# A change to a kernel

A Trainium2 kernel in Tile. Each change is traced through the code before it is run; then its result is given, and at the end why.

## The inputs

From the reference program:

~~~python
D_MODEL = 1024
BATCH = 1
SEQ = 256
DEPTH = 1
N_META = 16
DN_HEADS = 4
DN_HEAD_DIM = 128
DN_WIDTH = DN_HEADS * DN_HEAD_DIM
DN_CONV = 4
DN_CHUNK = 64
SB_HEADS = 8
SB_HEAD_DIM = 64
SB_WIDTH = SB_HEADS * SB_HEAD_DIM
SB_BLOCK = 128
N_BRANCH = 2
IN_COLS = 4 * DN_WIDTH + 2 * DN_HEADS + 3 * SB_WIDTH + N_BRANCH * D_MODEL
SPLIT_POINTS = [3 * DN_WIDTH, 4 * DN_WIDTH, 4 * DN_WIDTH + DN_HEADS, 4 * DN_WIDTH + 2 * DN_HEADS,
                4 * DN_WIDTH + 2 * DN_HEADS + 3 * SB_WIDTH]
COL_DN_V0 = 2 * DN_WIDTH
COL_SB_V0 = 4 * DN_WIDTH + 2 * DN_HEADS + 2 * SB_WIDTH
N_GROUPS = 4
EXPERTS_PER_GROUP = 8
TOP_K_IN_GROUP = 2
EXPERT_FF = 256
DEEPNORM_ALPHA = (2.0 * DEPTH) ** 0.25
DEEPNORM_BETA = (8.0 * DEPTH) ** -0.25
LN_EPS = 1e-5
RMS_EPS = 1e-6
kernel_name = "hybrid_gdn_stickbreak_hiermoe_block"
~~~

The reference program's inputs, by name, type and shape:

~~~text
x: float32 [1, 256, 1024]
meta_tokens: float32 [16, 1024]
ln_emb_g: float32 [1024]
ln_emb_b: float32 [1024]
w_in: float32 [1, 1024, 5640]
b_gate: float32 [1, 2, 1024]
dn_conv_w: float32 [1, 4, 1536]
dn_a_log: float32 [1, 4]
dn_dt_bias: float32 [1, 4]
dn_norm_g: float32 [1, 128]
w_branch_dn: float32 [1, 512, 1024]
w_branch_sb: float32 [1, 512, 1024]
w_out: float32 [1, 1024, 1024]
ln1_g: float32 [1, 1024]
ln1_b: float32 [1, 1024]
router_group_w: float32 [1, 1024, 4]
router_group_b: float32 [1, 4]
router_expert_w: float32 [1, 4, 1024, 8]
router_expert_b: float32 [1, 4, 8]
expert_w_gate: float32 [1, 4, 8, 1024, 256]
expert_w_up: float32 [1, 4, 8, 1024, 256]
expert_w_down: float32 [1, 4, 8, 256, 1024]
ln2_g: float32 [1, 1024]
ln2_b: float32 [1, 1024]
~~~

## The kernel

This version passes the check below. Parts that the changes do not touch are left out, as marked.

~~~python
from contextlib import ExitStack
import concourse.bass as bass
import concourse.tile as tile
from concourse import mybir
from concourse._compat import with_exitstack
F32 = mybir.dt.float32
F32R = mybir.dt.float32r
BF16 = mybir.dt.bfloat16
I32 = mybir.dt.int32
U32 = mybir.dt.uint32
AF = mybir.ActivationFunctionType
ALU = mybir.AluOpType
AX = mybir.AxisListType
PSUM = bass.MemoryType.PSUM
P = 128
D = 1024
KT = 8
NM = 16
NT = 256
L = NM + NT
HD = 4
HS = 8
NG = 4
EG = 8
# ... lines 25 to 30 stand in the diff
WB = 3
WR = 3
DVE_SUB = (6, 8, 10)
NW1 = 10
POOL_SUB = (1, 3)
POOL_ADD = ()
RT_AT = 2
XR_AT = (0, 6)
NW2 = 12
LN_EPS = 1e-5
RMS_EPS = 1e-6
ALPHA = 2.0 ** 0.25
NEG = -1.0e30
def f32(ap):
    return ap.bitcast(F32)
def bc(ap, shape):
    return ap.broadcast_to(shape)
def weave(fill, *chains):
    done = [0.0] * len(chains)
    live = [True] * len(chains)
    for _ in fill:
        for i, (g, n) in enumerate(chains):
            done[i] += n
            while live[i] and done[i] >= 1.0:
                done[i] -= 1.0
                live[i] = next(g, "end") != "end"
def drain(g):
    for _ in g:
        pass
@with_exitstack
def block_kernel(ctx: ExitStack, tc: tile.TileContext, io, out, dbg=None):
    nc = tc.nc
    V, A, G, T, S = nc.vector, nc.scalar, nc.gpsimd, nc.tensor, nc.sync
    ctx.enter_context(tc.manual_schedule(engines={mybir.EngineType.Pool}))
    A.preload_act_table_set("silu_and_others")
    const = ctx.enter_context(tc.tile_pool(name="const", bufs=1))
    psp_cm = tc.tile_pool(name="psp", bufs=1, space=PSUM)
    psp = psp_cm.__enter__()
    PB = {"acc": 2, "gd": 3, "sb": 3}
    def ps(tag, name):
        return psp.tile([P, 512], F32, tag=tag, bufs=PB[tag], name=name)
    def v4(t):
        return t.rearrange("p (h t) -> p h t", h=HD)
    late_cm = tc.tile_pool(name="late", bufs=1)
    lt = ctx.enter_context(late_cm)
    rg = ctx.enter_context(tc.tile_pool(name="rg", bufs=1, reuse_waits="tile"))
    br_cm = tc.tile_pool(name="br", bufs=1)
# ... lines 78 to 81 left out
    glp = ctx.enter_context(tc.tile_pool(name="glp", bufs=1, side="right", reuse_waits="tile"))
    x0_cm = tc.tile_pool(name="x0", bufs=1)
    x0 = x0_cm.__enter__()
    hx = pools["hx"].tile([P, 2048], F32, name="h1", tag="rd", bufs=1).rearrange("p (t d) -> p t d", t=2)
# ... lines 86 to 108 left out
    G.affine_select(ident, ident, pattern=[[-1, P]], compare_op=ALU.not_equal, fill=1.0, base=0, channel_multiplier=1)
    one1 = const.tile([P, 1], F32, name="one1")
    V.memset(one1, 1.0)
    half = ht.tile([P, HD], F32, name="half")
    V.memset(half, 0.5)
# ... lines 114 to 117 left out
    G.affine_select(le, le, pattern=[[1, P]], compare_op=ALU.is_ge, fill=0.0, base=0, channel_multiplier=-1)
    gt = ht.tile([P, P], F32, name="gt")
    G.memset(gt, 1.0)
    G.affine_select(gt, gt, pattern=[[-1, P]], compare_op=ALU.is_gt, fill=0.0, base=0, channel_multiplier=1)
    ones = ht.tile([P, P], F32, name="ones")
    G.memset(ones, 1.0)
    def same(t, b, n):
        t = t.rearrange("p (r j) -> p r j", j=b)
        G.affine_select(t, t, pattern=[[-b, n // b], [0, b]], compare_op=ALU.is_ge, fill=0.0, base=0, channel_multiplier=1)
        G.affine_select(t, t, pattern=[[b, n // b], [0, b]], compare_op=ALU.is_ge, fill=0.0, base=b - 1, channel_multiplier=-1)
# ... lines 128 to 158 left out
    A.copy(cols, ptr[:, :NROW])
# ... lines 160 to 166 left out
    for k in range(KT):
        pt = ps("gd" if k % 2 else "sb", f"pt{k}")
        for xa, n, c0 in ((xt[0], P, NM), (xm, NM, 0), (xt[1], P, NM + P)):
            T.transpose(pt[:, c0:c0 + n], xa[:n, k * P:(k + 1) * P], ident[:n, :n])
# ... lines 171 to 174 left out
        else:
            V.tensor_scalar(hf, pt[:, :L], gcol(k), bcol(k), op0=ALU.mult, op1=ALU.add)
            A.copy(hTh[:, k, :], hf)
        V.tensor_sub(hTl[:, k, :], hf, f32(hTh[:, k, :]))
    x0_cm.__exit__(None, None, None)
    gs_cm = tc.tile_pool(name="gs", bufs=1, reuse_waits="tile")
    mx = gs_cm.__enter__()
    wring = []
    def load_split(src, name, pool=None, bufs=WB, sub=None):
        a, b = src.shape[1:]
        wring.append(name)
        raw = lt.tile([P, 1024], F32, name=f"wr_{name}", tag=f"wr{len(wring) % WR}").rearrange("p (a b) -> p a b", a=a)
        both = (pool or rg).tile([P, 2048], F32R, name=f"ws_{name}", tag="rd", bufs=bufs)
        wh, wl = (both[:, i * 1024:(i + 1) * 1024].rearrange("p (a b) -> p a b", a=a) for i in range(2))
        S.dma_start(raw, src)
        A.copy(wh, raw)
        (sub or V).tensor_sub(wl, raw, f32(wh))
        return wh, wl
    def mm3(pt, lh, ll, rh, rl, first, last):
        T.matmul(pt, lh, rh, start=first, stop=False)
        T.matmul(pt, lh, rl, start=False, stop=False)
        T.matmul(pt, ll, rh, start=False, stop=last)
    w_in = io["w_in"].rearrange("(k p) c -> p k c", p=P)
    todo, split = [], []
    def columns(c0, n, n0, use):
        todo.extend((c0 + j * P, n0, use, j) for j in range(n // P))
# ... lines 201 to 218 left out
    idb = const.tile([P, P], BF16, name="idb")
# ... lines 220 to 224 left out
    def masks():
        G.memset(hsel, 1.0)
        G.affine_select(hsel, hsel, pattern=[[-16, HD]], compare_op=ALU.is_ge, fill=0.0, base=0, channel_multiplier=1)
        G.affine_select(hsel, hsel, pattern=[[16, HD]], compare_op=ALU.is_ge, fill=0.0, base=15, channel_multiplier=-1)
# ... lines 229 to 233 left out
        G.tensor_copy(idb, ident)
        G.tensor_scalar(negu, gt, NEG, None, op0=ALU.mult)
# ... lines 236 to 238 left out
        for b, m in off.items():
            v, o = (t.rearrange("p (r c j) -> p r c j", c=2, j=b // 2) for t in (m, ones))
            G.affine_select(v, o, pattern=[[b, P // b], [256, 2], [0, b // 2]], compare_op=ALU.is_ge, fill=0.0, base=b // 2 - 1 - 256, channel_multiplier=-1)
            if b < P:
                G.affine_select(v, v, pattern=[[-b, P // b], [0, 2], [0, b // 2]], compare_op=ALU.is_ge, fill=0.0, base=0, channel_multiplier=1)
# ... lines 244 to 246 left out
        G.affine_select(n2, n2, pattern=[[-1, P]], compare_op=ALU.not_equal, fill=1.0, base=0, channel_multiplier=1)
# ... lines 248 to 260 left out
    zT = mx.tile([P, 4, NT], F32, name="zT")
# ... lines 262 to 264 left out
    odT = [br.tile([P, HD, NT], F32R, name=f"od{n}") for n in "hl"]
    sqT = mx.tile([P, 4, NT], F32, name="sqT")
# ... lines 267 to 271 left out
    osT = [br.tile([P, 4, NT], F32R, name=f"os{n}") for n in "hl"]
# ... lines 273 to 276 left out
    def sq_use(pt, j):
        A.copy(sqT[:, j, :], pt[:, NM:L])
    def sk_use(pt, j):
        A.copy(skT[:, j, :], pt[:, :L])
    def sv_use(pt, j):
        t = mx.tile([P, L], F32, name=f"svT{j}", tag="svT", bufs=2)
        A.copy(t, pt[:, :L])
        pt2 = ps("sb", f"psv{j}")
        for i, (n, c0) in enumerate(((P, NM), (P, NM + P), (NM, 0))):
            T.transpose(pt2[:n, i * P:(i + 1) * P], t[:, c0:c0 + n], ident)
        cs = slice(j * P, (j + 1) * P)
        for i in range(2):
            A.copy(sv[i][:, cs], pt2[:, i * P:(i + 1) * P])
            A.copy(svm[i][32 * i:32 * i + NM, cs], pt2[:NM, 2 * P:3 * P])
    gate = br.tile([P, 16, NT], F32, name="gate")
# ... lines 292 to 313 left out
    baT = mx.tile([8, 64 + NT], F32, name="baT")
    A.copy(baT[:, 64:], pba[:8, NM:L])
    A.copy(baT[:, :64].rearrange("p (h t) -> p h t", h=HD), bc(pba[:8, None, :NM], [8, HD, NM]))
# ... lines 317 to 326 left out
    V.tensor_add(aa[:, :8].rearrange("p (c h) -> p c h", c=2), pb2[:, :, 4:], bc(dtb[:, None, :], [P, 2, HD]))
# ... lines 328 to 330 left out
    V.tensor_mul(jm, jm, bc(hsel[:, None, :], [64, 2, HD]))
    V.tensor_reduce(bb[:64, 8:9], jm[:, 0, :], axis=AX.X, op=ALU.add)
    V.tensor_reduce(aa[:64, 8:9], jm[:, 1, :], axis=AX.X, op=ALU.add)
# ... lines 334 to 341 left out
    def gating():
# ... lines 343 to 345 left out
        V.tensor_copy(xin[:, 2, :8].rearrange("p (c h) -> p c h", c=2), bc(alog[:, None, :], [P, 2, HD]))
# ... lines 347 to 349 left out
        V.tensor_reduce(xin[:64, 2, 8:9], je, axis=AX.X, op=ALU.add)
# ... lines 351 to 364 left out
        V.scalar_tensor_tensor(poly, poly, 1.0, zz, op0=ALU.add, op1=ALU.mult)
        V.tensor_scalar_mul(poly, poly, 2.0)
        V.scalar_tensor_tensor(poly, aa, 0.0, poly, op0=ALU.max, op1=ALU.add)
# ... lines 368 to 376 left out
    def invert(n, nh, mtf, name, box):
        bufs = 1 if n == 64 else 2
        def pst(nm):
            return ps("gd", f"{nm}{name}")[:n, :nh * n].rearrange("p (h t) -> p h t", h=nh)
        def level(b):
            mb = mx.tile([n, nh, n], F32R, name=f"mb{b}{name}", tag=f"mb{n}", bufs=2 * bufs)
            G.tensor_tensor(mb, mtf, bc(off[b][:n, None, :n], [n, nh, n]), op=ALU.mult)
# ... lines 384 to 386 left out
        V.tensor_mul(pT, mtf, bc(n2[:n, None, :n], [n, nh, n]))
# ... lines 388 to 390 left out
        A.copy(pN, p0)
# ... lines 392 to 394 left out
        while b <= top:
# ... lines 396 to 400 left out
            A.copy(xo, px)
            py = pst(f"y{b}")
            for h in range(nh):
                T.matmul(py[:, h, :], pT[:, h, :], xo[:, h, :], start=True, stop=True)
# ... lines 405 to 407 left out
            V.tensor_sub(pN, f32(pN), py)
# ... lines 409 to 416 left out
        V.tensor_sub(xo, bc(ident[:n, None, :n], [n, nh, n]), pe_)
# ... lines 418 to 427 left out
    def meta(box):
# ... lines 429 to 437 left out
        G.tensor_tensor(vsm, ssm, half[:64, :1], op=ALU.pow)
# ... lines 439 to 445 left out
        V.tensor_scalar(coef4, hsel, coefm, None, op0=ALU.mult)
# ... lines 447 to 472 left out
        A.copy(vpm, pv[:64, :P])
# ... lines 474 to 477 left out
        A.copy(St.rearrange("p h t -> p (h t)"), pS)
        box.append(St)
        yield
    def local(c, box):
        tok = slice(NM + c * P, NM + (c + 1) * P)
        Aall = mx.tile([P, HD, P], F32, name=f"Aall{c}", tag="gtmp", bufs=2)
        gc = gg[:, 4 * c:4 * c + 4]
        V.tensor_mul(Aall, bc(gt[:, None, :], [P, HD, P]), bc(gc[:, :, None], [P, HD, P]))
        pD = v4(ps("gd", f"pD{c}"))
        for h in range(HD):
            T.matmul(pD[:, h, :], Aall[:, h, :], le, start=True, stop=False)
            T.matmul(pD[:, h, :], idb, negu, start=False, stop=True)
# ... lines 490 to 492 left out
        V.tensor_mul(Es, E, bc(lt_[:, None, :], [P, HD, P]))
# ... lines 494 to 501 left out
        if c == 0:
            kd = mx.tile([P, HD, P], F32, name=f"kd{c}")
            V.tensor_mul(kd, pk, bc(esuf(c)[:, :, None], [P, HD, P]))
# ... lines 505 to 509 left out
        G.tensor_tensor(vs, ssk[:, :HD], half[:, :HD], op=ALU.pow)
# ... lines 511 to 517 left out
        V.tensor_add(mtf, mtf, bc(ident[:, None, :], [P, HD, P]))
# ... lines 519 to 529 left out
        V.tensor_scalar(rq, rq, RMS_EPS, float(P), op0=ALU.add, op1=ALU.mult)
        G.tensor_tensor(rq, rq, mhalf, op=ALU.pow)
# ... lines 532 to 536 left out
        V.tensor_mul(vsc, pv, bc(vs[:, :, None], [P, HD, P]))
# ... lines 538 to 543 left out
    def scan_state(c, st, box):
        kd, rq, s, tT, vsc, QL = box[0]
        St = st[-1]
        tok = slice(NM + c * P, NM + (c + 1) * P)
# ... lines 548 to 557 left out
        V.tensor_mul(vt, pvp, bc(s[:, :, None], [P, HD, P]))
# ... lines 559 to 584 left out
        G.tensor_tensor(sso, sso, mhalf, op=ALU.pow)
# ... lines 586 to 592 left out
        of = mx.tile([P, HD, P], F32, name=f"of{c}", tag="gtmp", bufs=2)
        V.tensor_mul(of, poT, zT[:, :, c * P:(c + 1) * P])
        A.copy(odT[0][:, :, c * P:(c + 1) * P], of)
# ... lines 596 to 600 left out
        live = [a, b]
# ... lines 602 to 614 left out
    def stick_breaking():
        for j in range(4):
            po = ps("sb", f"po{j}")
            for e in range(2):
                h = 2 * j + e
                r = slice(64 * e, 64 * e + 64)
                pz = ps("sb", f"pz{h}")
                for c, (c0, n) in enumerate(((0, N0), (N0, N1))):
                    T.matmul(pz[:, c0:c0 + n], sqT[r, j, c * P:(c + 1) * P], skT[r, j, :n], start=True, stop=False)
                    T.matmul(pz[:, c0 + n - P:c0 + n], idb, negm, start=False, stop=True)
# ... lines 625 to 628 left out
                for c0, n in ((0, N0), (N0, N1)):
                    k_ = kp[:, c0:c0 + n][:, ::-1]
                    V.tensor_tensor_scan(k_, k_, bc(one1, [P, n]), 1.0, op0=ALU.mult, op1=ALU.mult)
                    V.tensor_mul(sg[:, c0 + NM:c0 + n - 1], sg[:, c0 + NM:c0 + n - 1], kp[:, c0 + NM + 1:c0 + n])
# ... lines 633 to 637 left out
                for i, c0 in enumerate((NM, N0 + NM, N0 + NM + P)):
                    T.transpose(pw[:, i * P:(i + 1) * P], sg[:, c0:c0 + P], ident)
                T.transpose(pw[:64, 3 * P:4 * P], wm, ident)
                wT = mx.tile([P, 3, P], F32, name=f"wT{h}", tag="wT", bufs=2)
                A.copy(wT.rearrange("p a b -> p (a b)"), pw[:, :3 * P])
                wTm = mx.tile([64, P], F32, name=f"wTm{h}", tag="wTm", bufs=2)
                V.tensor_copy(wTm, pw[:64, 3 * P:4 * P])
                hc = slice(64 * h, 64 * h + 64)
                T.matmul(po[r, :P], sv[0][:, hc], wT[:, 0, :], start=True, stop=False)
                T.matmul(po[r, :P], svm[0][:, hc], wTm, start=False, stop=True)
                T.matmul(po[r, P:NT], sv[0][:, hc], wT[:, 1, :], start=True, stop=False)
                T.matmul(po[r, P:NT], sv[1][:, hc], wT[:, 2, :], start=False, stop=False)
                T.matmul(po[r, P:NT], svm[1][:, hc], wTm, start=False, stop=True)
                yield
            osf = mx.tile([P, NT], F32, name=f"osf{j}", tag="osf", bufs=2)
            A.copy(osf, po[:, :NT])
            A.copy(osT[0][:, j, :], osf)
# ... lines 655 to 657 left out
    def parameter_rows():
# ... lines 659 to 664 left out
        for i in (0, 32):
            G.affine_select(self_, self_, pattern=[[-1, 24]], compare_op=ALU.not_equal, fill=1.0, base=-i, channel_multiplier=1)
        for i, v in ((40, ALPHA), (32, 1.0), (8, ALPHA)):
            G.affine_select(asc, asc, pattern=[[0, 1]], compare_op=ALU.is_ge, fill=v, base=-i, channel_multiplier=1)
        for i, nm in enumerate(("ln1_g", "ln1_b", "ln2_g", "ln2_b", "ln_emb_g", "ln_emb_b")):
            for r in (0, 32):
                S.dma_start(lnr[r + 4 * i:r + 4 * i + 4, :], io[nm].rearrange("(n c) -> n c", n=4))
        V.tensor_scalar(lnr, lnr, asc, None, op0=ALU.mult)
        A.copy(sel, self_)
        A.copy(RB[:24], lnr[:24])
        A.copy(lnh[32:], lnr[32:])
        V.tensor_sub(RB[32:], lnr[32:], f32(lnh[32:]))
    def row(pt, i, n, start, stop):
        for q in range(2):
            c = 4 * i + 2 * n + q
            T.matmul(pt[:, q * NT:(q + 1) * NT], bc(sel[:, c:c + 1], [56, P]), RB, start=start, stop=stop)
# ... lines 681 to 687 left out
    wr = glp.tile([P, 512], F32, name="wr", tag="gl", bufs=1)[:, :KT * (NG + NE)].rearrange("p (k c) -> p k c", k=KT)
    S.dma_start(wr[:, :, :NG], io["router_group_w"].rearrange("(k p) c -> p k c", p=P))
    for g in range(NG):
        S.dma_start(wr[:, :, NG + g * EG:NG + (g + 1) * EG], io["router_expert_w"][g].rearrange("(k p) e -> p k e", p=P))
# ... lines 692 to 698 left out
    raw = {}
# ... lines 700 to 702 left out
    taken = {"gu": 0, "rd": 0}
    def unit(tag, name):
        order = gu_order if tag == "gu" else dn_order
        k = order[taken[tag] % len(order)]
        taken[tag] += 1
        return pools[k].tile([P, 4096 if tag == "gu" else 2048], F32, name=name, tag=tag, bufs=order.count(k))
    def load_gu(*es):
        for e in es:
            if e < NE:
                raw[e] = [unit("gu", f"gu{e}").rearrange("p (a k f) -> p a k f", a=2, k=KT), None]
                for a_, nm in enumerate(("expert_w_gate", "expert_w_up")):
                    S.dma_start(raw[e][0][:, a_], io[nm][e].rearrange("(p k) f -> p k f", k=KT))
    def load_dn(*es):
        for e in es:
            if e < NE:
                raw[e][1] = unit("rd", f"dn{e}").rearrange("p (r d) -> p r d", r=2)
                S.dma_start(raw[e][1], io["expert_w_down"][e].rearrange("(p r) d -> p r d", r=2))
# ... lines 720 to 722 left out
    mgT = [tl.tile([P, KT, NT], F32R, name=f"mg{n}") for n in "hl"]
# ... lines 724 to 743 left out
    def router():
# ... lines 745 to 751 left out
        A.copy(ln1c, plc[:, :2 * KT])
        for i, (o, c) in enumerate(((wrb, KT), (wr, 0))):
            G.tensor_tensor(o, wr, bc(ln1c[:, c:c + KT][:, :, None], [P, KT, NG + NE]), op=ALU.mult)
            V.tensor_reduce(wrk[:, i, :], o.rearrange("p k c -> p c k"), axis=AX.X, op=ALU.add)
        pws = ps("gd", "pws")[:, :2 * (NG + NE)].rearrange("p (i c) -> p i c", i=2)
        T.matmul(pws, bc(one1, [P, P]), wrk, start=True, stop=True)
        V.tensor_add(bias, bias, pws[:, 0, :])
        V.tensor_copy(wsum, pws[:, 1, :])
    def residual(n):
        for i, op in ((4, ALU.mult), (5, ALU.add)):
            pt = ps("gd", f"pem{i}{n}")
            row(pt, i, n, True, True)
            gb = tl.tile([P, 512], F32, name=f"gb{i}{n}", tag="gbr", bufs=2)
            A.copy(gb, pt)
# ... lines 766 to 768 left out
    for f in range(0, KT, 2):
        ws = [(weights(f), odT), (weights(f + 1), osT)]
        for j in range(2):
            cs = slice(j * P, (j + 1) * P)
            pts = []
            for b, ((wh, wl), o_) in enumerate(ws):
                pt = ps("acc" if b else "sb", f"pbr{f + j}_{b}")
                for k in range(4):
                    mm3(pt[:, :NT], wh[:, k, cs], wl[:, k, cs], o_[0][:, k, :], o_[1][:, k, :], k == 0, k == 3)
                pts.append(pt)
            t0 = tl.tile([P, NT], F32, name=f"m0{f + j}", tag="m0", bufs=2)
            t1 = tl.tile([P, NT], F32, name=f"m1{f + j}", tag="m1", bufs=2)
            V.tensor_mul(t0, pts[0][:, :NT], gate[:, f + j, :])
            V.tensor_mul(t1, pts[1][:, :NT], gate[:, 8 + f + j, :])
            (G if f + j in POOL_ADD else V).tensor_tensor(t0, t0, t1, op=ALU.add)
            A.copy(mgT[0][:, f + j, :], t0)
# ... lines 785 to 790 left out
    xn_cm = tc.tile_pool(name="xn", bufs=1, reuse_waits="tile")
    xn = ctx.enter_context(xn_cm)
# ... lines 793 to 796 left out
    hv = [h1[t].rearrange("p (q k) -> p k q", k=KT) for t in range(2)]
    st1 = [keep.tile([P, 2, 6], F32, name=f"st1{i}") for i in range(2)]
    xnh, xnl = [], []
    spill = nc.dram_tensor("spill", (NT, D), F32).ap()
    def logits_half(t, n):
        pt = ps("sb", f"h1T{t}{n}")
# ... lines 803 to 805 left out
        for i, cp in enumerate((V.tensor_copy, A.copy)):
            cp(h1T[:, 2 * i:2 * i + 2, :], pt[:, i * NT:(i + 1) * NT].rearrange("p (k t) -> p k t", k=2))
        plg = plgs[t]
        for k in range(4):
            T.matmul(plg, h1T[:, k, :], wr[:, 4 * n + k, :], start=n + k == 0, stop=n == 1 and k == 3)
    def scale_residual(t):
        G.tensor_tensor(h1[t], h1[t], g1s, op=ALU.mult)
    def logits(t, pool):
# ... lines 814 to 823 left out
        A.activation(h1[t], h1[t], AF.Identity, bias=nmr, scale=r)
        for l_, n in ((xnh, "h"), (xnl, "l")):
            l_.append(pool.tile([P, 1024], F32R, name=f"xn{n}{t}", tag=f"xn{t}{n}").rearrange("p (k q) -> p k q", k=KT))
        A.dma_start(spill[t * P:(t + 1) * P, :], h1[t])
        A.copy(xnh[t], hv[t])
        G.tensor_sub(xnl[t], hv[t], f32(xnh[t]))
    desc = keep.tile([P, EG], F32, name="desc")
    G.iota(desc, [[-1, EG]], base=EG, channel_multiplier=0, allow_small_or_imprecise_dtypes=True)
# ... lines 832 to 834 left out
    def route(t):
        def s_(name, n=NG * EG):
            return keep.tile([P, n], F32, name=f"{name}{t}", tag=f"r{name}", bufs=1)
        gl, el = lg[:, t, :NG], lg[:, t, NG:].rearrange("p (g e) -> p g e", g=NG)
        v3 = lambda x: x.rearrange("p (g e) -> p g e", g=NG)
        d3 = bc(desc[:, None, :], [P, NG, EG])
        x3 = lambda m: bc(m[:, :, None], [P, NG, EG])
        V.tensor_reduce(gm[:, t, :], gl, axis=AX.X, op=ALU.max)
        a, b, og = s_("ga", NG), s_("gb", 1), s_("go", NG)
        V.scalar_tensor_tensor(a, gl, gm[:, t, :], desc[:, :NG], op0=ALU.is_equal, op1=ALU.mult)
        V.tensor_reduce(b, a, axis=AX.X, op=ALU.max)
        V.tensor_scalar(og, a, b, None, op0=ALU.is_equal)
        x, ms = el, []
        for i in range(2):
            m, a, b, o = s_(f"m{i}", NG), s_("a"), s_("b", NG), s_("o")
            V.tensor_reduce(m, x, axis=AX.X, op=ALU.max)
            V.tensor_tensor(v3(a), x, x3(m), op=ALU.is_equal)
            V.tensor_tensor(v3(a), v3(a), d3, op=ALU.mult)
            V.tensor_reduce(b, v3(a), axis=AX.X, op=ALU.max)
            V.tensor_tensor(v3(o), v3(a), x3(b), op=ALU.is_equal)
# ... lines 855 to 862 left out
        V.tensor_reduce(dm[:, t, :], ms[0], axis=AX.X, op=ALU.add)
    plgs = [ps("gd", f"plg{t}")[:, :NG + NE] for t in range(2)]
    for n in range(2):
        pts = [ps("acc", f"pw{n}_{t}") for t in range(2)]
        ns = slice(n * 512, (n + 1) * 512)
        if n:
            ws = [weights(12)] + [load_split(*stream[13 + i], wo, 3, G if 13 + i in POOL_SUB else V) for i in range(3)]
            load_gu(0, 1, 2, 3)
            load_dn(0, 1, 2)
            g1s = f32(lt.tile([P, 1024], F32R, name="g1s", tag="wr0"))
            for i in range(2):
                pt = ps("sb", f"pg1s{i}")
                row(pt, 0, i, True, True)
                A.copy(g1s[:, i * 512:(i + 1) * 512], pt)
        steps = [(t, i) for t in range(2) for i in range(4)] if n else [(t, i) for i in range(4) for t in range(2)]
        for t, i in steps:
            wh, wl = ws[i] if n else weights(8 + i)
            ts_ = slice(t * P, (t + 1) * P)
            for k in range(2):
                kk = 2 * i + k
                mm3(pts[t], mgT[0][:, kk, ts_], mgT[1][:, kk, ts_], wh[:, k, :], wl[:, k, :], kk == 0, kk == KT - 1)
            if i == 3:
                V.scalar_tensor_tensor(h1[t][:, ns], h1[t][:, ns], ALPHA, pts[t], op0=ALU.mult, op1=ALU.add)
                V.bn_stats(st1[t][:, n, :], h1[t][:, ns])
                if n == 0:
                    logits_half(t, 0)
                elif t == 0:
                    logits(t, xn)
    wo_cm.__exit__(None, None, None)
    mo = ctx.enter_context(tc.tile_pool(name="mo", bufs=1, reuse_waits="tile"))
    rt_cm = tc.tile_pool(name="rt", bufs=1, reuse_waits="tile")
    rt = rt_cm.__enter__()
    oneb = rt.tile([P, P], BF16, name="oneb")
    G.memset(oneb, 1.0)
    offs = rt.tile([P, 1 + NE], F32, name="offs")
    G.memset(offs[:, 0:1], 1.0)
    iot = rt.tile([P, NSLOT], F32, name="iot")
    G.iota(iot, [[1, NSLOT]], base=1, channel_multiplier=0, allow_small_or_imprecise_dtypes=True)
    logits(1, xn)
    tl_cm.__exit__(None, None, None)
    psp_cm.__exit__(None, None, None)
    pools["ee"] = ctx.enter_context(tc.tile_pool(name="ee", bufs=1, side="right", reuse_waits="tile"))
    load_dn(3)
    load_gu(4, 5)
    load_dn(4, 5)
    psm = ctx.enter_context(tc.tile_pool(name="psm", bufs=1, space=PSUM, reuse_waits="tile"))
# ... lines 909 to 917 stand in the diff
        for _ in range(n):
            T.matmul(pwm[:src.shape[1], :P], src, ident, start=True, stop=True)
    warm_up(lg.rearrange("p t c -> p (t c)"), NW1, "pwm1")
    def r2(name, n=1):
        return rt.tile([P, 2, n], F32, name=name)
    pr = pm("y", "pr")
    T.matmul(pr[:, :NE], ltb, asb[:, 0, :], start=True, stop=True)
    T.matmul(pr[:, NE:2 * NE], oneb, asb[:, 0, :], start=True, stop=False)
    T.matmul(pr[:, NE:2 * NE], ltb, asb[:, 1, :], start=False, stop=True)
    T.matmul(pr[:, 2 * NE:3 * NE], oneb, asb[:, 0, :], start=True, stop=False)
    T.matmul(pr[:, 2 * NE:3 * NE], oneb, asb[:, 1, :], start=False, stop=True)
    rkc = rt.tile([P, 3, NE], F32, name="rkc")
    V.tensor_scalar_min(rkc[:, 2, :], pr[:, 2 * NE:3 * NE], float(CAP))
    V.tensor_copy(rkc[:, :2, :].rearrange("p a e -> p (a e)"), pr[:, :2 * NE])
    warm_up(rkc.rearrange("p a e -> p (a e)"), NW2, "pwm2")
    rk = rkc[:, :2, :]
    cnt = rt.tile([1, NE], F32, name="cnt")
    A.copy(cnt, pr[:1, 2 * NE:3 * NE])
    V.tensor_tensor_scan(offs[:, 1:], bc(one1, [P, NE]), rkc[:, 2, :], 1.0, op0=ALU.mult, op1=ALU.add)
    pos = rt.tile([P, 2, NE], F32, name="pos")
    V.tensor_add(pos, rk, bc(offs[:, None, :NE], [P, 2, NE]))
    V.scalar_tensor_tensor(pos, rk, float(CAP), pos, op0=ALU.is_lt, op1=ALU.mult)
    q2, psel = rt.tile([P, 2, 2, NE], F32, name="q2"), rt.tile([P, 2, 2], F32, name="psel")
    V.tensor_mul(q2, AA, bc(pos[:, None, :, :], [P, 2, 2, NE]))
    V.tensor_reduce(psel, q2, axis=AX.X, op=ALU.add)
    xp = ctx.enter_context(tc.tile_pool(name="xp", bufs=1, side="right", reuse_waits="tile"))
    XS = xp.tile([P, KT, NSLOT + CAP], F32, name="XS")
    XA = f32(lt.tile([P, 1024], F32R, name="XA", tag="wr2").rearrange("p (k s) -> p k s", k=KT))
    S2 = lt.tile([P, 1024], F32R, name="S2", tag="wr1").rearrange("p (t s) -> p t s", t=2)
    S1 = [S2[:, t, :] for t in range(2)]
    px = {}
    def gather(c, k, tag):
        pt = px[c, k] = pm(tag, f"px{c}{k}").rearrange("p (k s) -> p k s", k=2)
        for i in range(2):
            for t in range(2):
                s_ = S1[t][:, c * NT:(c + 1) * NT]
                T.matmul(pt[:, i, :], xnh[t][:, k + i, :], s_, start=t == 0, stop=False)
                T.matmul(pt[:, i, :], xnl[t][:, k + i, :], s_, start=False, stop=t == 1)
    def affine(dst, src, k, eng):
        if eng is A:
            A.activation(dst, src, AF.Identity, bias=b1[:, k:k + 1], scale=g1[:, k:k + 1])
        else:
            eng.tensor_scalar(dst, src, g1[:, k:k + 1], b1[:, k:k + 1], op0=ALU.mult, op1=ALU.add)
    for c in range(2):
        cs_ = slice(c * NT, (c + 1) * NT)
        for t in range(2):
            s_ = S1[t][:, cs_]
            V.tensor_scalar(s_, iot[:, cs_], psel[:, 0, t:t + 1], None, op0=ALU.is_equal)
            V.scalar_tensor_tensor(s_, iot[:, cs_], psel[:, 1, t:t + 1], f32(s_), op0=ALU.is_equal, op1=ALU.add)
        for k in range(0, KT, 2):
            gather(c, k, ("g", "g", "t", "y")[k // 2] if c else f"y{k // 4}{k // 2 % 2}")
            if c == 0:
                for i in range(2):
                    affine(XA[:, k + i, :], px[c, k][:, i, :2 * CAP], k + i, A if i else V)
# ... lines 972 to 994 stand in the diff
    V.scalar_tensor_tensor(t0, rk, 1.0, asb, op0=ALU.add, op1=ALU.mult)
    V.tensor_scalar_add(mrk, t0, -1.0)
    rkT = mo.tile([NE, NT], BF16, name="rkT")
    ge, gp = r2("ge", NG), r2("gp")
    V.tensor_sub(ge, gl, bc(gm, [P, 2, NG]))
    A.activation(ge, ge, AF.Sigmoid, scale=-1.0)
    V.reciprocal(ge, ge)
    V.tensor_scalar_add(ge, ge, -1.0)
    V.tensor_reduce(gp, ge, axis=AX.X, op=ALU.add)
    V.reciprocal(gp, gp)
    CW = []
    for i in range(2):
        w_ = r2(f"w{i}")
        A.activation(w_, dm, AF.Sigmoid, scale=(1.0, -1.0)[i])
        V.tensor_mul(w_, w_, gp)
        c = mo.tile([P, 2, NE], F32, name=f"cw{i}")
        V.tensor_mul(c, AA[:, i], bc(w_, [P, 2, NE]))
        CW.append(c)
    A.activation(rt.tile([P, 2, 1], F32, name="warmed"), dm, AF.Silu)
# ... lines 1014 to 1027 stand in the diff
    hd = []
    occ = mo.tile([P, 1], F32, name="occ")
# ... lines 1030 to 1051 stand in the diff
        prk = pm("t", "prk")
# ... lines 1053 to 1087 stand in the diff
    def overflow(t, hT, ow):
        S.dma_start(ow[:, :1024], spill[t * P:(t + 1) * P, :])
        for k4 in range(2):
            pt = pm("g", f"opt{t}{k4}")
            for k in range(4):
                T.transpose(pt[:, k * P:(k + 1) * P], ow[:, :1024].rearrange("p (q k) -> p k q", k=KT)[:, 4 * k4 + k, :], ident)
            for k in range(4):
                affine(hT[:, 4 * k4 + k, :], pt[:, k * P:(k + 1) * P], 4 * k4 + k, V)
        with tc.For_i(0, NE, 1) as e:
            one = bass.ds(e, 1)
            V.tensor_copy(occ, cov[:, t, one])
            og = pm("g", f"og{t}")
            for k2 in range(0, KT, 2):
                ogu = ow[:, :1024].rearrange("p (i k f) -> p i k f", k=2, i=2)
                for i, nm in enumerate(("expert_w_gate", "expert_w_up")):
                    S.dma_start(ogu[:, i], io[nm][one].rearrange("o (p k) f -> p (o k) f", k=KT)[:, k2:k2 + 2, :])
                for k in range(2):
                    T.matmul(og, hT[:, k2 + k, :], ogu[:, :, k, :], start=k2 + k == 0, stop=k2 + k == KT - 1)
            oo = f32(xn.tile([P, 1024], F32R, name=f"oh{t}", tag="xn0h"))[:, :512]
            oh = oo[:, :FF]
            A.activation(oh, og[:, :FF], AF.Silu)
            V.scalar_tensor_tensor(oh, og[:, FF:], occ, oh, op0=ALU.mult, op1=ALU.mult)
            pt = pm("t", f"ot{t}")
            for r in range(2):
                T.transpose(pt[:, r * P:(r + 1) * P], oh.rearrange("p (q r) -> p r q", r=2)[:, r, :], ident)
            oT = oo[:, FF:].rearrange("p (a b) -> p a b", a=2)
            A.copy(oT.rearrange("p a b -> p (a b)"), pt[:, :NT])
            for n in range(2):
                cs_ = slice(n * 512, (n + 1) * 512)
                odn = ow[:, 1024:].rearrange("p (r d) -> p r d", r=2)
                S.dma_start(odn, io["expert_w_down"][one].rearrange("o (p r) d -> p (o r) d", r=2)[:, :, cs_])
                for r in range(2):
                    T.matmul(y[t][n], oT[:, r, :], odn[:, r, :], start=False, stop=False)
    G.memset(XS[:, :, NSLOT:], 0.0)
# ... lines 1122 to 1171 stand in the diff
        for t in range(2):
            V.bn_stats(st2[t][:, n, :], y[t][n])
    mv2, nm2, rs2, nr2 = (const.tile([P, 2, w], F32, name=f"{n}2") for n, w in (("mv", 2), ("nm", 1), ("rs", 1), ("nr", 1)))
    for t in range(2):
        V.bn_aggr(mv2[:, t, :], st2[t])
    G.tensor_scalar(rs2, mv2[:, :, 1:2], LN_EPS, None, op0=ALU.add)
    G.tensor_tensor(rs2, rs2, mhalf[:, :2, None], op=ALU.pow)
    V.tensor_scalar_mul(nm2, mv2[:, :, 0:1], -1.0)
    norm = [(nm2[:, t, :], rs2[:, t, :], nr2[:, t, :]) for t in range(2)]
    hx = unit("rd", "o").rearrange("p (t d) -> p t d", t=2)
    def quarter(t, n):
        return hx[:, t, :][:, n * 512:(n + 1) * 512], slice(n * 512, (n + 1) * 512), t, n
    o, ns, t, n = quarter(1, 1)
    nmu, r, nmr = norm[1]
    V.tensor_mul(nmr, nmu, r)
    A.activation(o, y[t][n], AF.Identity, bias=nmr, scale=r)
    G.tensor_tensor(o, o, g2[:, ns], op=ALU.mult)
    G.tensor_tensor(o, o, b2[:, ns], op=ALU.add)
    A.dma_start(out[P:, ns], o)
    for o, ns, t, n in (quarter(0, 0), quarter(0, 1), quarter(1, 0)):
        V.scalar_tensor_tensor(o, y[t][n], norm[t][0], g2[:, ns], op0=ALU.add, op1=ALU.mult)
        V.scalar_tensor_tensor(o, o, norm[t][1], b2[:, ns], op0=ALU.mult, op1=ALU.add)
        S.dma_start(out[t * P:(t + 1) * P, ns], o)
_SHAPES = {
    "x": (NT, D), "meta_tokens": (NM, D), "ln_emb_g": (D,), "ln_emb_b": (D,), "w_in": (D, 5640), "b_gate": (2, D),
    "dn_conv_w": (4, 1536), "dn_a_log": (HD,), "dn_dt_bias": (HD,), "dn_norm_g": (P,), "w_branch_dn": (512, D),
    "w_branch_sb": (512, D), "w_out": (D, D), "ln1_g": (D,), "ln1_b": (D,), "router_group_w": (D, NG),
    "router_group_b": (NG,), "router_expert_w": (NG, D, EG), "router_expert_b": (NE,),
    "expert_w_gate": (NE, D, FF), "expert_w_up": (NE, D, FF), "expert_w_down": (NE, FF, D), "ln2_g": (D,), "ln2_b": (D,),
}
def kernel(**inputs):
    import numpy as np
    import concourse.bacc as bacc
    from concourse.bass_utils import run_bass_kernel_spmd
    nc = bacc.Bacc("TRN2", target_bir_lowering=False, num_devices=1, dynamic_dma_scratch_size=1024)
    arrays, io = {}, {}
    for name, shape in _SHAPES.items():
        a = np.ascontiguousarray(np.asarray(inputs[name]).reshape(shape))
        arrays[name] = a
        io[name] = nc.dram_tensor(name, shape, mybir.dt.from_np(a.dtype), kind="ExternalInput").ap()
    out = nc.dram_tensor("out", (NT, D), F32, kind="ExternalOutput").ap()
    with tile.TileContext(nc) as tc:
        block_kernel(tc, io, out)
    r = run_bass_kernel_spmd(nc, [arrays], core_ids=[0])
    return r.results[0]["out"].reshape(1, NT, D)
~~~

## The check

Each version is built for the chip and then run in the instruction-level simulator with its race detector on. The run must end, and the outputs must be finite and agree with the reference within bounds. A version can fail by a data race, a semaphore race, a deadlock, NaN or inf, wrong values, a read of memory that it has not written, or a refusal by the build. The simulator fills memory that was never written with NaN and refuses most reads of bytes that still belong to an earlier tile. Tile gives a tile its slot at its first write; tiles of one tag take their slots in the order in which the code first writes them, while other ready work may be reordered; a deadlock over slots is found when the kernel is built. The race detector takes semaphore waits and drains, with what follows from them, as order. Queue order serves between TensorE's matmuls and transposes, except in the row-tile case below; on another engine it does not order a compute instruction's write after an earlier compute instruction's read, whatever the distance. It also counts as data races, when nothing orders them, two engines on one PSUM bank and 32-partition quadrant, reads included; two matmuls from different row tiles of one tiling mode into one bank and quadrant; and two Pool instructions in which different Q7 cores both read or both write the same 16 partitions, the cores being counted from each operand's start partition. A wait on an engine's compute instruction covers its earlier compute instructions. Most reads of SBUF or PSUM bytes last written under another tensor's name are refused, padding included.

## Change 1, to the kernel above

~~~diff
--- before.py
+++ after.py
@@ -25,6 +25,7 @@
 NE = NG * EG
 FF = 256
 CAP = 64
+QC = 32
 NSLOT = 2 * NT
 GU_EX, DN_EX = 4, 3
 GU_EE, GU_MP = 2, 1
@@ -909,9 +910,10 @@
     def pm(tag, name):
         return psm.tile([P, 512], F32, tag=tag, bufs=2 if tag == "g" else 1, name=name)
     scale_residual(1)
-    smod = mo.tile([P, 1], F32, name="smod")
-    G.iota(smod[:CAP], [[0, 1]], base=0, channel_multiplier=1, allow_small_or_imprecise_dtypes=True)
-    G.iota(smod[CAP:], [[0, 1]], base=0, channel_multiplier=1, allow_small_or_imprecise_dtypes=True)
+    smod = mo.tile([P, 3], F32, name="smod")
+    for w, c, b in ((CAP, 0, 0), (QC, 1, 0), (QC, 2, QC)):
+        for i in range(0, P, w):
+            G.iota(smod[i:i + w, c:c + 1], [[0, 1]], base=b, channel_multiplier=1, allow_small_or_imprecise_dtypes=True)
     gl = lg[:, :, :NG]
     def warm_up(src, n, name):
         pwm = pm("g", name)
@@ -972,23 +974,27 @@
     offi = mo.tile([1, NE], I32, name="offi")
     V.tensor_scalar_add(offi, offs[:1, :NE], -1.0)
     xsd = {}
-    def slots(e, eng):
-        j, h = e // 2, e % 2
-        if h == 0:
-            xsd[j] = f32(lt.tile([P, 1024], F32R, name=f"xs{j}", tag=f"wr{j % 2}").rearrange("p (k s) -> p k s", k=KT))
+    def slots(u, i, eng, part=0):
+        es, w = units[u]
+        e = es[i]
+        if i == 0:
+            xsd[u, part] = f32(lt.tile([P, 1024], F32R, name=f"xs{u}{part}", tag=f"wr{(u + part) % 2}").rearrange("p (k s) -> p k s", k=KT))
         et = mybir.EngineType.Activation if eng is A else mybir.EngineType.DVE
         off_ = nc.values_load(offi[0:1, e:e + 1], engines=(et,), min_val=0, max_val=CAP if e < 2 else NSLOT) if e else 0
-        win = (XA if e < 2 else XS)[:, :, bass.ds(off_, CAP)] if e else XA[:, :, :CAP]
-        dst = xsd[j][:, :, CAP * h:CAP * h + CAP]
-        (A.copy if eng is A else V.tensor_copy)(dst, win)
-    slots(0, A)
-    slots(1, V)
+        win = (XA if e < 2 else XS)[:, :, bass.ds(off_ + part * w, w)] if e else XA[:, :, :w]
+        (A.copy if eng is A else V.tensor_copy)(xsd[u, part][:, :, w * i:w * i + w], win)
+    units = [((2 * j, 2 * j + 1), CAP) for j in range(2)] + [(tuple(range(q, q + 4)), QC) for q in range(4, NE - 4, 4)]
+    NQ = len(units) - 2
+    units += [((2 * j, 2 * j + 1), CAP) for j in range(NE // 2 - 2, NE // 2)]
+    slots(0, 0, A)
+    slots(0, 1, V)
     for c in (1, 0):
         for k in range(KT):
             affine(XS[:, k, c * NT:(c + 1) * NT], px[c, k - k % 2][:, k % 2, :], k, A if k % 2 else V)
-    cmax = rt.tile([1, 1], F32, name="cmax")
-    V.tensor_reduce(cmax, cnt, axis=AX.X, op=ALU.max)
-    cmi = mo.tile([1, 1], I32, name="cmi")
+    cmax = rt.tile([1, EG], F32, name="cmax")
+    V.tensor_reduce(cmax, cnt.rearrange("p (q c) -> p q c", c=4), axis=AX.X, op=ALU.max)
+    V.tensor_reduce(cmax[:, :1], cmax, axis=AX.X, op=ALU.max)
+    cmi = mo.tile([1, EG], I32, name="cmi")
     V.tensor_copy(cmi, cmax)
     mrk = mo.tile([P, 2, NE], BF16, name="mrk")
     t0 = rt.tile([P, 2, NE], F32, name="mrk0")
@@ -1014,14 +1020,14 @@
     cov = mo.tile([P, 2, NE], F32, name="cov")
     V.tensor_add(cov, CW[0], CW[1])
     V.scalar_tensor_tensor(cov, rk, float(CAP), cov, op0=ALU.is_ge, op1=ALU.mult)
-    rhs = glp.tile([P, 512], F32, name="rh", tag="gl", bufs=1).rearrange("p (i s) -> p i s", i=4)
+    rhs = glp.tile([P, 512], F32, name="rh", tag="gl", bufs=1)[:, :4 * CAP].rearrange("p (i s) -> p i s", i=4)
     for i in range(2):
         q, a = rt.tile([P, 2, NE], F32, name=f"qr{i}"), r2(f"rs{i}")
         V.scalar_tensor_tensor(q, rk, 1.0, AA[:, i], op0=ALU.add, op1=ALU.mult)
         V.tensor_reduce(a, q, axis=AX.X, op=ALU.add)
         for t in range(2):
-            V.tensor_scalar(rhs[:, 2 * i + t, :].rearrange("p (a s) -> p a s", a=2), bc(iot[:, None, :CAP], [P, 2, CAP]), a[:, t, :], None, op0=ALU.is_equal)
-    cs = mo.tile([P, NE // 2], F32, name="cs")
+            V.tensor_scalar(rhs[:, 2 * i + t, :], iot[:, :CAP], a[:, t, :], None, op0=ALU.is_equal)
+    cs = mo.tile([P, 2 * NQ + 4], F32, name="cs")
     rt_cm.__exit__(None, None, None)
     mp = pools["mp"] = ctx.enter_context(tc.tile_pool(name="mp", bufs=1, reuse_waits="tile"))
     load_gu(6)
@@ -1030,22 +1036,24 @@
     two = lambda t: [t[:, i * NT:(i + 1) * NT] for i in range(2)]
     sct = two(lt.tile([P, 1024], F32R, name="sc", tag="wr2"))
     gst = two(f32(xn.tile([P, 1024], F32R, name="gs", tag="xn1l")))
-    half = lambda h: slice(CAP * h, CAP * h + CAP)
     pgd, pyd, ptd = {}, {}, {}
-    def gate_up(j, ks):
-        if 0 in ks:
-            pgd[j] = pm("g", f"pg{j}")
-        for k in ks:
-            for h in range(2):
-                T.matmul(pgd[j][half(h), :], xsd[j][:, k, half(h)], raw[2 * j + h][0][:, :, k, :], start=k == 0, stop=k == KT - 1)
+    def cols_of(u):
+        es, w = units[u]
+        return [(e, slice(w * i, w * i + w)) for i, e in enumerate(es)]
+    def gate_up(u, part=0):
+        pgd[u, part] = pm("g", f"pg{u}{part}")
+        for k in range(KT):
+            for e, c in cols_of(u):
+                T.matmul(pgd[u, part][c, :], xsd[u, part][:, k, c], raw[e][0][:, :, k, :], start=k == 0, stop=k == KT - 1)
     def weigh():
         pt = pm("y", "pcs")
-        for i in range(2):
-            for t in range(2):
-                T.matmul(pt[:, :NE], rhs[:, 2 * i + t, :], CW[i][:, t, :], start=t + i == 0, stop=t + i == 2)
-        pc2 = pt[:, :NE].rearrange("p (j h) -> p h j", h=2)
-        V.tensor_copy(cs[:CAP], pc2[:CAP, 0, :])
-        V.tensor_copy(cs[CAP:], pc2[CAP:, 1, :])
+        for o, n_, e0, c0, w in ((0, NQ, 4, 0, QC), (NQ, NQ, 4, QC, QC), (2 * NQ, 2, 0, 0, CAP), (2 * NQ + 2, 2, NE - 4, 0, CAP)):
+            n = P // w
+            for i in range(2):
+                for t in range(2):
+                    for c in range(n):
+                        T.matmul(pt[w * c:w * c + w, o:o + n_], rhs[:, 2 * i + t, c0:c0 + w], CW[i][:, t, e0 + c:e0 + c + n * n_ - n + 1:n], start=t + i == 0, stop=t + i == 2)
+        V.tensor_copy(cs, pt[:, :2 * NQ + 4])
         both = glp.tile([P, 512], F32, name="hd", tag="gl", bufs=1).rearrange("p (i r s) -> p i r s", i=2, r=2)
         hd.extend(both[:, i] for i in range(2))
     def ranks():
@@ -1053,35 +1061,39 @@
         for t in range(2):
             T.matmul(prk[:NE, t * P:(t + 1) * P], mrk[:, t, :], idb, start=True, stop=True)
         A.copy(rkT, prk[:NE, :NT])
-    def scatter_map(j):
-        ptd[j] = pm("t", f"pt{j}")
-        for h in range(2):
-            T.matmul(ptd[j][half(h), NT:], bc(idb[:NE, 2 * j + h:2 * j + h + 1], [NE, CAP]), rkT, start=True, stop=True)
-        V.tensor_scalar(sct[j % 2], ptd[j][:, NT:], smod, None, op0=ALU.is_equal)
-    def activate(j):
-        pg, gs = pgd.pop(j), gst[j % 2]
+    def scatter_map(u, part=0):
+        pt = ptd[u, part] = pm("t", f"pt{u}{part}")
+        for e, c in cols_of(u):
+            T.matmul(pt[c, NT:], bc(idb[:NE, e:e + 1], [NE, units[u][1]]), rkT, start=True, stop=True)
+        i = 0 if units[u][1] == CAP else 1 + part
+        V.tensor_scalar(sct[(u + part) % 2], pt[:, NT:], smod[:, i:i + 1], None, op0=ALU.is_equal)
+    def activate(u, part=0):
+        pg, gs = pgd.pop((u, part)), gst[(u + part) % 2]
+        i = u - 2 + part * NQ if units[u][1] == QC else 2 * NQ + (u if u < 2 else u - NQ)
         A.activation(gs, pg[:, :FF], AF.Silu)
-        V.scalar_tensor_tensor(gs, pg[:, FF:], cs[:, j:j + 1], gs, op0=ALU.mult, op1=ALU.mult)
-    def turn(j):
-        hv = gst[j % 2].rearrange("p (q r) -> p r q", r=2)
-        pt = ptd.pop(j)
+        V.scalar_tensor_tensor(gs, pg[:, FF:], cs[:, i:i + 1], gs, op0=ALU.mult, op1=ALU.mult)
+    def turn(u, part=0):
+        hv = gst[(u + part) % 2].rearrange("p (q r) -> p r q", r=2)
+        pt = ptd.pop((u, part))
         for r in range(2):
             T.transpose(pt[:, r * P:(r + 1) * P], hv[:, r, :], ident)
-        A.copy(hd[j % 2], pt[:, :NT].rearrange("p (r s) -> p r s", r=2))
-    def down(j, n, tag):
-        py = pm(tag, f"py{j}{n}")
+        A.copy(hd[(u + part) % 2], pt[:, :NT].rearrange("p (r s) -> p r s", r=2))
+    yyn = [0]
+    def down(u, n, tag, part=0):
+        py = pm(tag, f"py{u}{n}{part}")
         for r in range(2):
-            for h in range(2):
-                T.matmul(py[half(h), :], hd[j % 2][:, r, half(h)], raw[2 * j + h][1][:, r, n * 512:(n + 1) * 512], start=r == 0, stop=r == 1)
-        yy = xn.tile([P, 1024], F32R, name=f"yy{j}{n}", tag=("xn0h", "xn0l", "xn1h")[(2 * j + n) % 3]).rearrange("p (a b) -> p a b", a=2)
+            for e, c in cols_of(u):
+                T.matmul(py[c, :], hd[(u + part) % 2][:, r, c], raw[e][1][:, r, n * 512:(n + 1) * 512], start=r == 0, stop=r == 1)
+        yy = xn.tile([P, 1024], F32R, name=f"yy{u}{n}{part}", tag=("xn0h", "xn0l", "xn1h")[yyn[0] % 3]).rearrange("p (a b) -> p a b", a=2)
+        yyn[0] += 1
         A.copy(yy[:, 0, :], py)
         V.tensor_sub(yy[:, 1, :], py, f32(yy[:, 0, :]))
-        pyd[j, n] = yy
-    def scatter(j, n):
-        yy = pyd.pop((j, n))
-        for p_ in range(2):
-            for t in range(2):
-                T.matmul(y[t][n], sct[j % 2][:, t * P:(t + 1) * P], yy[:, p_, :], start=False, stop=p_ == 1 and j == NE // 2 - 1)
+        pyd[u, n, part] = yy
+    def scatter(u, n, part=0, ts=(0, 1)):
+        yy = pyd[u, n, part]
+        for t in ts:
+            for p_ in range(2):
+                T.matmul(y[t][n], sct[(u + part) % 2][:, t * P:(t + 1) * P], yy[:, p_, :], start=False, stop=p_ == 1 and u == len(units) - 1)
     def residual_add(n, t):
         T.matmul(y[t][n], ident, h1[t][:, n * 512:(n + 1) * 512], start=True, stop=False)
         row(y[t][n], 1, n, False, False)
@@ -1122,50 +1134,106 @@
     y = [[pm(f"y{t}{n}", f"y{t}{n}") for n in range(2)] for t in range(2)]
     ms = tc.manual_schedule(engines={mybir.EngineType.PE, mybir.EngineType.Activation, mybir.EngineType.DVE})
     ms.__enter__()
-    NJ = NE // 2
-    for t in range(2):
+    NU = len(units)
+    three = (mybir.EngineType.PE, mybir.EngineType.Activation, mybir.EngineType.DVE)
+    def next_slots(u):
+        if u < NU:
+            for i in range(len(units[u][0])):
+                slots(u, i, V if i % 2 else A)
+    def pairs(a, first):
+        b = a + 1
+        gate_up(a)
+        next_slots(b)
+        if first:
+            load_gu(7, 8)
+            for t in range(2):
+                for n in range(2):
+                    residual_add(n, t)
+            load_dn(6)
+            weigh()
+            ranks()
+        scatter_map(a)
+        activate(a)
+        gate_up(b)
+        if first:
+            load_gu(9, 10)
+        turn(a)
+        next_slots(b + 1)
+        scatter_map(b)
+        activate(b)
+        if not first:
+            overflow_all()
+            second_rows()
+        down(a, 0, "y")
+        turn(b)
+        down(a, 1, "g")
+        if first:
+            load_dn(7, 8)
+        scatter(a, 0)
+        down(b, 0, "y")
+        scatter(a, 1)
+        down(b, 1, "g")
+        if first:
+            load_dn(9, 10)
+            for n in range(2):
+                scatter(b, n)
+        else:
+            for t in range(2):
+                for n in range(2):
+                    scatter(b, n, ts=(t,))
+    def four(u):
+        e0 = units[u][0][0]
+        gate_up(u)
+        scatter_map(u)
+        activate(u)
+        most = nc.values_load(cmi[0:1, e0 // 4:e0 // 4 + 1], engines=three, min_val=0, max_val=NT)
+        turn(u)
+        with tc.If(most > QC):
+            for i in range(4):
+                slots(u, i, V if i % 2 else A, 1)
+            gate_up(u, 1)
+            scatter_map(u, 1)
+            activate(u, 1)
+            turn(u, 1)
+        last = e0 + 8 == NE
+        if last:
+            load_gu(NE - 1)
+            load_dn(*range(NE - 5, NE - 1))
+        else:
+            load_gu(*range(e0 + 7, e0 + 11))
+        next_slots(u + 1)
         for n in range(2):
-            residual_add(n, t)
-    weigh()
-    ranks()
-    for j in range(NJ + 1):
-        if j < NJ:
-            gate_up(j, range(2))
-        if j > 1:
-            scatter(j - 2, 1)
-        if j < NJ:
-            scatter_map(j)
-            gate_up(j, range(2, 4))
-        if j > 0:
-            down(j - 1, 0, "y")
-        if j + 1 < NJ:
-            slots(2 * j + 2, A)
-            slots(2 * j + 3, V)
-        if j < NJ:
-            gate_up(j, range(4, KT))
-            if j == 0:
-                load_dn(6)
-            load_gu(2 * j + 7, 2 * j + 8)
-            activate(j)
-        if j > 0:
-            scatter(j - 1, 0)
-            down(j - 1, 1, "y" if j < NJ else "g")
-            load_dn(2 * j + 5, 2 * j + 6)
-        if j < NJ:
-            turn(j)
-        if j == NJ - 1:
-            most = nc.values_load(cmi[0:1, 0:1], min_val=0, max_val=NT)
-            with tc.If(most > CAP):
-                ow = unit("rd", "ow")
-                hT = f32(lt.tile([P, 1024], F32R, name="hT", tag="wr0").rearrange("p (k s) -> p k s", k=KT))
-                for t_ in range(2):
-                    overflow(t_, hT, ow)
-    scatter(NJ - 1, 1)
-    g2, b2 = (f32(lt.tile([P, 1024], F32R, name=f"{n}2s", tag=t)) for n, t in (("g", "wr0"), ("b", "wr1")))
-    for i, n, tag in ((2, 0, "g"), (3, 0, "g"), (2, 1, "y"), (3, 1, "t")):
-        pt = pm(tag, f"ln2{i}{n}")
-        row(pt, i, n, True, True)
-        A.copy((g2, b2)[i - 2][:, n * 512:(n + 1) * 512], pt)
+            down(u, n, "yg"[n])
+        for n in range(2):
+            scatter(u, n)
+        with tc.If(most > QC):
+            for n in range(2):
+                down(u, n, "yg"[n], 1)
+            for n in range(2):
+                scatter(u, n, 1)
+        if last:
+            load_dn(NE - 1)
+        elif e0 + 12 < NE:
+            load_dn(*range(e0 + 7, e0 + 11))
+    def overflow_all():
+        most = nc.values_load(cmi[0:1, 0:1], min_val=0, max_val=NT)
+        with tc.If(most > CAP):
+            ow = unit("rd", "ow")
+            hT = f32(lt.tile([P, 1024], F32R, name="hT", tag="wr0").rearrange("p (k s) -> p k s", k=KT))
+            for t_ in range(2):
+                overflow(t_, hT, ow)
+    g2b2 = []
+    def second_rows():
+        g2b2.extend(f32(lt.tile([P, 1024], F32R, name=f"{n}2s", tag=t)) for n, t in (("g", "wr0"), ("b", "wr1")))
+        for i, n, tag in ((2, 0, "g"), (3, 0, "y"), (2, 1, "g"), (3, 1, "y")):
+            pt = pm(tag, f"ln2{i}{n}")
+            row(pt, i, n, True, True)
+            A.copy(g2b2[i - 2][:, n * 512:(n + 1) * 512], pt)
+    pairs(0, True)
+    for u in range(2, NU - 2):
+        four(u)
+    pairs(NU - 2, False)
+    g2, b2 = g2b2
     ms.__exit__(None, None, None)
     st2 = [const.tile([P, 2, 6], F32, name=f"st2{t}", tag="st", bufs=3) for t in range(2)]
     for n in range(2):
~~~

### Trace

1. Diff in order.
 - `QC = 32` is added.
 - `smod` grows to [128,3], written by ten iotas.
 - `slots` takes unit, index and part; its `xs{u}{part}` tile uses tag `wr{(u+part)%2}`.
 - `units` is added: two pairs, quads, two pairs.
 - `cmax` and `cmi` become [1,8].
 - `rhs` is half as wide, [128,4,64]; `cs` is [128, 2*NQ+4].
 - `gate_up`, `weigh`, `scatter_map`, `activate`, `turn`, `down` and `scatter` take (unit, part). PSUM tags stay "g" (2 bufs), "t" (1), "y" (1), plus four `y{t}{n}`.
 - The main loop becomes `pairs(0, True)`, `four(u)` and `pairs(NU - 2, False)`, with two `tc.If` blocks per quad. `overflow_all()` and `second_rows()` move inside the last `pairs`.

2. Unit numbers. With NE = 32, `range(4, 28, 4)` gives 6 quads, so NQ = 6 and NU = 10. Units 0,1 hold experts 0-3, units 2..7 hold 4-27, units 8,9 hold 28-31. `cs` has 16 columns. `activate`: u=2 part 0 gives 0; u=7 part 1 gives 11; u=0 gives 12; u=8 gives 12+8-6=14; u=9 gives 15. All are in range.

3. `weigh`. For (0, 6, 4, 0, 32): n=4, and c=3 selects `7:28:4`, which is 7,11,…,27, six columns. For (14, 2, 28, 0, 64): c=1 selects `29:32:2`, which is 29 and 31. Does one group's `start=True` spoil another? On trn2 it clears bits over bank × written quadrants, not data. The inner loop over c puts each chain in its own quadrant or pair of quadrants, and a later `o` group starts only after the earlier group's last matmul. Nothing accumulates afterwards into the older columns. All 128 partitions × 16 columns are written before `V.tensor_copy(cs, pt[:, :2 * NQ + 4])`.

4. `rhs` content. `iot[:, :CAP]` is 1..64, compared with rank+1. Columns 32:64 serve part 1, ranks 32..63, and `smod` column 2 has base QC. `smod` column 1 runs 0..31 in each quadrant. These agree.

5. `slots` bounds. XS has 512+64 = 576 columns; the largest window is 512 + 1*32 + 32 = 576. The tail is zeroed by `G.memset(XS[:, :, NSLOT:], 0.0)`. In bounds.

6. Row tiles. `gate_up`, `down` and `weigh` contract over all 128 rows; quads write at PSUM partitions 0/32/64/96, that is, column tiles. `scatter_map` contracts over rows 0..31 only, one row tile. No two row tiles share a bank and quadrant.

7. Pool iotas. `smod[64:128]` (column 0) and `smod[96:128]` (column 1) start at different partitions, so different cores write partitions 96-127. Does a wait stand between? The bytes are disjoint by column, and the lines do not show whether Tile adds one. The printed lines leave it open.

8. Quads, u=2. `gate_up(2)` fills a "g" bank; `scatter_map(2)` takes the "t" bank; `activate(2)` frees "g"; `turn(2)` makes the last use of "t". Only then does the If run `scatter_map(2, 1)`, taking "t" again. `xs21` has tag wr1; its last owner `xs10` was read out by `gate_up(1)`. `sct[1]` and `gst[1]` have no pending readers, since `scatter(1, …)` ended in `pairs(0)`. `next_slots(3)` takes wr1 after the If. A middle quad u=5 has the parities swapped and is otherwise alike.

9. Weights. `load_gu(7, 8)` follows `gate_up(0)`, and the quad at e0=4 loads 11..14 after both its gate passes. The last quad, e0=24, loads 31 and down-weights 27..30 before its `down`, which needs 27; the slot order in lines 700-702 is left out, so the ring length is not checked.

10. First `pairs`, tag "t". `ranks()` takes it for `prk`, copied out by `A.copy(rkT, …)`. `scatter_map(0)` takes it next, `turn(0)` ends it, `scatter_map(1)` takes it, `turn(1)` ends it. Between `scatter_map(1)` and `turn(1)` only `activate(1)` and `down(0, 0, "y")` run, neither on "t". It flows.

11. Last `pairs`, a=8, b=9. In code order: `turn(8)`, `scatter_map(9)`, `activate(9)`, `overflow_all()`, `second_rows()`, `down(8, 0, "y")`, `turn(9)`. Who owns "t" when the overflow body begins? `scatter_map(9)` executed `pt = ptd[u, part] = pm("t", …)` and wrote its upper half. `turn(9)` has not run; it will do `pt = ptd.pop((u, part))`, transpose into `pt[:, r * P:(r + 1) * P]` and copy that out. So `pt90` stays live until `A.copy(hd[…], pt[:, :NT]…)` in `turn(9)`.

12. Does the overflow path want "t"? In `overflow`: `pt = pm("t", f"ot{t}")`, first written by `T.transpose(pt[:, r * P:…], oh…)`. `bufs=2 if tag == "g" else 1` gives "t" one slot. All 8 banks are named (four y, "y", "t", two "g"), so there is no spare. The If is runtime-conditional, but its body is built whatever the input.

13. Can the order bend? `ms` covers PE, Activation and DVE, so PE order is the written one: the transposes into `ot0` precede those of `turn(9)`. The first write of `ot0` needs `pt90` released; that release needs `turn(9)`'s transposes and copy, which come after the whole If on the same engines. The If is also a unit, so `turn(9)` cannot slip inside. This is a cycle. The old loop had `turn(j)` ahead of `if j == NJ - 1:`, so the slot was free there; the move took that away.

14. Other tags at that point. "g": `pg8` and `pg9` were consumed by `activate`, so `opt`/`og` get slots. `hT` takes wr0, whose `xs80` was read by `gate_up(8)`. `xn0h` for `oh` held an already scattered `yy`. `second_rows` uses "g" and "y", both free. Only "t" is blocked.

15. Weighing. The cycle on "t" holds on every schedule and for every input, and slot deadlocks are found while the kernel is built, before any simulated race or value could appear. The iota question of step 7 is only possible and would come later. The forecast is a deadlock over the single "t" slot between `pt90` and `ot0`.

Verdict before the run: it deadlocks (chance of passing: 4 in 100).

### Result

The version deadlocked.

~~~text
DeadlockException: Deadlock detected!
Tile ot0_5819 (needed by I-5764, BassTileConditionalBlock from kernel.py::1220) is waiting for a slot of tag 't' of pool 'psm' (bufs=1); all of that tag's slots are held by pt90_5744.
If the tiles on a line above must be live at the same time, raise bufs= for their tag or give some of them another tag.
  line 1281, in kernel: with tile.TileContext(nc) as tc:
~~~

## Trying a fix

Steps 11 to 13 found this fault: in the message ot0_5819 is the overflow transpose tile, pt90_5744 unit 9's part 0 tile, bufs=1 the single "t" slot, I-5764 the conditional block. The repair must run `turn(b)` before `overflow_all()`; its destination `hd[1]` is free there.

~~~diff
--- before.py
+++ after.py
@@ -1162,9 +1162,9 @@
         scatter_map(b)
         activate(b)
+        turn(b)
         if not first:
             overflow_all()
             second_rows()
         down(a, 0, "y")
-        turn(b)
         down(a, 1, "g")
         if first:
~~~

The copy in `turn(9)` now ends `pt90` before the conditional block, so `ot0` gets the slot. `hd[0]` still waits for `down(8)`, while `hd[1]` holds unit 9 untouched by the overflow. In the first pair `turn(1)` merely precedes `down(0, 0, "y")`. The remaining risk is what the deadlock hid: the left-out weight ring, or the `smod` iotas, where different Q7 cores write the same partitions. A pass is more likely than not. Chance of passing: 70 in 100.

The patched version passed the check.

The run confirms that the cycle on "t" is gone and that neither risk of the forecast failed the check; it was not run on a chip. The patch cures the fault for the check. It also changes an order that the cure does not need: in the first pairs `turn(1)` now stands ahead of `down(0, 0, "y")` on PE, where no overflow block follows. Moving `overflow_all()` and `second_rows()` behind `turn(b)` would be another place, unproven. The word "must" before the patch is too strict: running `turn(b)` first is not the only repair, since `ot0` and `ot1` could take another tag that is free there, such as "y", as the message suggests; that is unproven too.

## Why change 1 failed

The deciding rule, that a tag with `bufs=1` has one slot and so holds one live tile at a time, comes from the code and the message. The If is scheduled as one unit and its body is built whatever `most` is, so an unlikely overflow does not excuse a missing slot.

On a chip. The build stops while the instructions are being ordered, so no program exists and nothing reaches a chip.

The trace in hindsight. Steps 11 to 13 decided it and hold: they name holder and waiter and give the lost order of `turn(j)`. One detail of step 1 is false: it lists `weigh` among the functions that take (unit, part), but `def weigh():` takes no argument; the verdict does not rest on it. Step 7 left the overlapping Pool iotas open; the patched version has the same iota lines and its simulated run met no race, which settles them for the checker only. Step 9 left the ring length unchecked because lines 700-702 are left out; the patched version built and ran with the same loads.

To carry over. When a block that allocates tiles, even under a runtime `tc.If`, is moved in a manually ordered stream, list for each tag that it takes the tiles already written whose last use comes after the new place, and see that the tag's `bufs` leaves as many slots as the block needs, which can be more than one.
